# A change to a kernel

A Trainium2 kernel in raw Bass. Each change is traced through the code before it is run; then its result is given, and at the end why.

## The inputs

From the reference program:

~~~python
D_MODEL = 1024
BATCH = 1
SEQ = 256
DEPTH = 2
D_A = 512
CONV_WIDTH = 3
H_B = 4
DK_B = 128
DV_B = 128
D_BK = H_B * DK_B
D_BV = H_B * DV_B
HGRN_CHUNK = 16
G_C = 4
GC_CH = 128
D_C = G_C * GC_CH
SGU_CHUNK = 128
D_FF = 2816
N_EXPERTS = 8
TOP_K = 2
D_FF_EXPERT = 2816
N_DENSE = (DEPTH + 1) // 2
N_MOE = DEPTH // 2
N_IN = 3 * D_A + 2 * D_BK + 2 * D_BV + 2 * D_C + 3 * D_MODEL
EPS = 1e-6
LB_FLOOR = 1e-30
kernel_name = "hybrid_conv_hgrn2_gmlp_moe_adaln"
_drawn_inputs = setup_inputs
def setup_inputs(seed: int = 0) -> dict:
    key = jax.random.key(seed)
    ks = jax.random.split(key, 32)
    f32 = jnp.float32
    def nrm(k, shape, scale):
        return jax.random.normal(k, shape, f32) * scale
    return {
        "x": nrm(ks[0], (BATCH, SEQ, D_MODEL), 1.0),
        "c": nrm(ks[1], (BATCH, D_MODEL), 1.0),
        "ada_w": nrm(ks[2], (DEPTH, D_MODEL, 6 * D_MODEL), D_MODEL ** -0.5),
        "ada_b": nrm(ks[3], (DEPTH, 6 * D_MODEL), 0.02),
        "norm_mix_w": 1.0 + nrm(ks[4], (DEPTH, D_MODEL), 0.02),
        "norm_ffn_w": 1.0 + nrm(ks[5], (DEPTH, D_MODEL), 0.02),
        "w_in": nrm(ks[6], (DEPTH, D_MODEL, N_IN), D_MODEL ** -0.5),
        "conv_w": nrm(ks[7], (DEPTH, CONV_WIDTH, D_A), CONV_WIDTH ** -0.5),
        "hgrn_lb_logits": nrm(ks[8], (DEPTH, D_BK), 0.5),
        "hgrn_norm_w": 1.0 + nrm(ks[9], (DEPTH, D_BV), 0.02),
        "sgu_norm_w": 1.0 + nrm(ks[10], (DEPTH, D_C), 0.02),
        "sgu_w": nrm(ks[11], (DEPTH, G_C, SGU_CHUNK, SGU_CHUNK), SGU_CHUNK ** -0.5),
        "sgu_b": 1.0 + nrm(ks[12], (DEPTH, G_C, SGU_CHUNK), 0.1),
        "w_br_a": nrm(ks[13], (DEPTH, D_A, D_MODEL), D_A ** -0.5),
        "w_br_b": nrm(ks[14], (DEPTH, D_BV, D_MODEL), D_BV ** -0.5),
        "w_br_c": nrm(ks[15], (DEPTH, D_C, D_MODEL), D_C ** -0.5),
        "w_o": nrm(ks[16], (DEPTH, D_MODEL, D_MODEL), D_MODEL ** -0.5),
        "ffn_w1": nrm(ks[17], (N_DENSE, D_MODEL, D_FF), D_MODEL ** -0.5),
        "ffn_w3": nrm(ks[18], (N_DENSE, D_MODEL, D_FF), D_MODEL ** -0.5),
        "ffn_w2": nrm(ks[19], (N_DENSE, D_FF, D_MODEL), D_FF ** -0.5),
        "moe_router_w": nrm(ks[20], (N_MOE, D_MODEL, N_EXPERTS), D_MODEL ** -0.5),
        "moe_router_b": nrm(ks[21], (N_MOE, N_EXPERTS), 0.01),
        "moe_w1": nrm(ks[22], (N_MOE, N_EXPERTS, D_MODEL, D_FF_EXPERT), D_MODEL ** -0.5),
        "moe_w3": nrm(ks[23], (N_MOE, N_EXPERTS, D_MODEL, D_FF_EXPERT), D_MODEL ** -0.5),
        "moe_w2": nrm(ks[24], (N_MOE, N_EXPERTS, D_FF_EXPERT, D_MODEL), D_FF_EXPERT ** -0.5),
        "final_norm_w": 1.0 + nrm(ks[25], (D_MODEL,), 0.02),
    }
def setup_inputs(seed=0):
    import zlib
    import numpy as np
    out = dict(_drawn_inputs(seed))
    spreads = {}
    factors = {'hgrn_lb_logits': 3.821,
     'hgrn_norm_w': 14.009,
     'sgu_norm_w': 17.71,
     'moe_router_b': 33.455,
     'final_norm_w': 7.944,
     'norm_ffn_w': 3.29}
    for name, (base, spread) in spreads.items():
        noise = np.random.default_rng([zlib.crc32(name.encode()), seed]).standard_normal(out[name].shape)
        drawn = base * np.exp(spread * noise) if base else spread * noise
        out[name] = __import__('jax').numpy.asarray(drawn.astype(out[name].dtype))
    for name, factor in factors.items():
        out[name] = (out[name] * factor).astype(out[name].dtype)
    return out
~~~

## The kernel

This version passes the check below. Parts that the changes do not touch are left out, as marked.

~~~python
from contextlib import ExitStack
import concourse.bass as bass
from concourse import mybir
P = 128
F32 = mybir.dt.float32
F32R = mybir.dt.float32r
I32 = mybir.dt.int32
U32 = mybir.dt.uint32
U8 = mybir.dt.uint8
ALU = mybir.AluOpType
ACT = mybir.ActivationFunctionType
AX_X = mybir.AxisListType.X
T = 256
TT = T // P
D = 1024
KD = D // P
HB = 4
FF = 2816
NF = FF // P
NE = 8
DEPTH = 2
# ... lines 22 to 36 left out
BRANCHES = ["a", "c", "b"]
ADA_B, LB_ROW, NA_ROWS = 0, 96, 104
NMIX, NFFN, CONV, HNW, SNW, NB_ROWS = 0, 16, 32, 56, 64, 72
PIECE = 1024
GROUPS = [list(range(4 * g, min(4 * g + 4, NF))) for g in range(-(-NF // 4))]
HID_PIECES = [8 if len(g) == 4 else 4 for g in GROUPS]
HID = sum(HID_PIECES)
NPC = HID + NF
RAW = 11
SPL = 6
AHEAD = SPL - 1
assert NPC % RAW == 0 and NPC % SPL == 0 and NPC % 3 == 0
NADA = 6 * DEPTH
START = [(s, h, p) for h in range(2) for s in (1, 0) for p in range(4)]
DIRECT = [(1, 0, 2), (0, 0, 2)]
PRODUCTS = [piece for piece in START if piece not in DIRECT]
START_GROUPS = HEAD_GROUPS[:2]
START_UNITS = [(0, g, j) for g in START_GROUPS for j in range(2)]
ADA_ORDER = [0, 1, 2, 3, 4, 5, 6, 7, 11, 8, 9, 10]
FFN_ADA = [5, 6, 7]
# ... lines 57 to 63 stand in the diff
assert sum(FFN_TAKE) == KD * len(FFN_ADA)
FFN_SUMS = {next(p for p in range(NF // 2) if sum(FFN_TAKE[:p + 1]) >= KD * (n + 1)) + 1: s
            for n, s in enumerate(FFN_ADA)}
G_END = [sum(HID_PIECES[:g + 1]) for g in range(len(GROUPS))]
G_W1 = [G_END[g] - HID_PIECES[g] // 2 for g in range(len(GROUPS))]
GATHER_AT = HID + 8
LAST_TURN = 2
def unit_plan():
    plan = [("c", "D")] + [(("x", j), "A") for j in range(4)] + [(("vec", 0), "A")]
    for l in range(DEPTH):
        for g in HEAD_GROUPS:
            plan += [((l, g, j), "A" if g in ("f", "ab", "ac", "i", "u") else "D") for j in range(2)]
            if l == 0 and g == "q":
                plan += [(("wt", 0), "D"), (("wt", 1), "D")]
        for b in BRANCHES:
            plan += [((l, "gate" + b, j), "A") for j in range(4)]
            plan += [((l, "y" + b, j), "D") for j in range(4)]
        plan += [((l, "wo", j), "D") for j in range(4)]
        if l == 0:
            plan += [(("ffn", j), "D") for j in range(NF)] + [(("mod", s), "D") for s in DOWN_ADA]
    plan += [("logits", "D"), ("rank", "D")]
    plan += [(("htok", j), "A") for j in range(4)] + [(("xtok", j), "A") for j in range(4)]
    plan += [(("g2", j), "A") for j in range(2)]
    return plan
def event_plan():
    plan = []
    for l in range(DEPTH):
        if l == 0:
            plan += [((0, "norm1"), "A"), (("half", 0), "D"), (("half", 1), "D")]
        else:
# ... lines 94 to 101 stand in the diff
    plan += [("gather0", "tokens")]
    return plan
UNITS = unit_plan()
EVENTS = event_plan()
UNIT_AT = {k: n for n, (k, _) in enumerate(UNITS)}
EVENT_AT = {k: n for n, (k, _) in enumerate(EVENTS)}
def unit_signals():
    used = direct = 0
    signal = {}
    for key, _ in UNITS:
        kind = key[1] if len(key) == 3 and isinstance(key, tuple) else key[0]
        if kind in START_GROUPS and key[0] == 0:
            used += 1
            signal[key] = ("used", used, used)
        elif kind in ("i", "v", "ffn"):
            used += 4 if key[-1] % 2 == 0 else 0
            signal[key] = ("used", used, used)
        elif kind in HEAD_GROUPS or kind in ("gatea", "gateb", "gatec", "wo", "ya", "yb", "yc"):
            used += 1 if kind[0] == "y" else 2
# ... lines 121 to 129 stand in the diff
def dense_pieces():
    sections = iter(ADA_ORDER)
    out = []
    def section():
        s = next(sections)
        return [(("ada", k), "ada_w", s // 6, k * P, (s % 6) * D, PIECE) for k in range(KD)]
    section(), section()
    for h in range(2):
        for piece in START:
            s, half, p = piece
            if half == h:
                kind = ("mod", DIRECT.index(piece)) if piece in DIRECT else ("start", PRODUCTS.index(piece))
                out.append((kind, "ada_w", 0, 2 * p * P, s * D + 512 * h, 512))
        if h:
            out += [("split", "w_in", 0, h * 512, COLS[g] + 256 * j, 256) for g in START_GROUPS for j in range(2)]
    for l in range(DEPTH):
# ... lines 146 to 160 left out
        for b in BRANCHES:
            gates = [("split", "w_in", l, q * 512, GATE0[b] + 256 * j, 256) for j in range(4) for q in range(2)]
            ada = section() if b != BRANCHES[0] else []
            for q, gate in enumerate(gates):
                out += [gate] + ada[q:q + 1]
            out += [("split", "w_br_" + b, l, 0, 256 * j, 256) for j in range(4)]
        out += [("split", "w_o", l, q * 512, 256 * j, 256) for j in range(4) for q in range(2)]
        if l == 0:
            ada = sum((section() for _ in FFN_ADA), [])
            for pair in range(NF // 2):
                out += [("split", w, 0, q * 512, 256 * pair, 256) for w in ("ffn_w1", "ffn_w3") for q in range(2)]
                out += ada[:FFN_TAKE[pair]]
                ada = ada[FFN_TAKE[pair]:]
            assert not ada
            ada = sum((section() for _ in DOWN_ADA), [])
            for f in range(NF):
                out += [("split", "ffn_w2", 0, f * P, 0, PIECE)] + ada[:DOWN_TAKE[f]]
                ada = ada[DOWN_TAKE[f]:]
    assert next(sections, None) is None
# ... lines 180 to 182 left out
SPLIT_POS = [pos for pos, p in enumerate(PIECES) if p[0] == "split"]
ADA_POS = [pos for pos, p in enumerate(PIECES) if p[0][0] in ("ada", "start")]
MOD_POS = [pos for pos, p in enumerate(PIECES) if p[0][0] == "mod"]
# ... lines 186 to 188 left out
ADA_DONE = {s: START_ADA + KD * n for n, s in enumerate(s for s in ADA_ORDER if s != 1)}
ZERO_AT = {SPLIT_POS[NSPLIT - 4 * (3 * len(BRANCHES) + 2) + 8 + 2 * n]: b for n, b in enumerate(ZERO_BLOCKS)}
FFN_END = SIGNAL["ffn", NF - 1][2]
assert len(SPLIT_POS) == NSPLIT and len(ADA_POS) == NADA * KD - len(DIRECT)
def emptied(plan, upto, who):
    return sum(1 for _, w in plan[:upto + 1] if w == who)
def program(nc, x, c, ada_w, ada_b, norm_mix_w, norm_ffn_w, w_in, conv_w, lb_logits, hgrn_norm_w,
# ... lines 196 to 198 left out
    with ExitStack() as ctx:
# ... lines 200 to 207 left out
        raw = sb("raw", [P, RAW, PIECE])
# ... lines 209 to 213 left out
        hidE = sb("hidE", [P, 2, NF, CAP], F32R)
        xE = sb("xE", [P, 2, KD, CAP], F32R)
        sb("spare", [P, max(3 * KD * T - 2 * (NF + KD) * CAP, 0) + 2])
        adacc = sb("adacc", [P, D])
        xT = sb("xT", [P, KD, T])
        sig = sb("sig", [P, 4, 512])
        with ExitStack() as ffn:
            hid_hi = ffn.enter_context(nc.sbuf_tensor("hid_hi", [P, NF + 2, T], F32R))
            hid_16 = ffn.enter_context(nc.sbuf_tensor("hid_16", [P, 16, T], F32R))
        work = sb("work", [P, 10, 1024])
# ... lines 224 to 228 left out
        mod = sb("mod", [P, DEPTH, 48])
        wm = sb("wm", [P, DEPTH, 2, KD])
        cact = sb("cact", [P, KD])
        lbs = sb("lbs", [P, DEPTH, 3, HB])
        ident = sb("ident", [P, P])
        ones = sb("ones", [P, P])
# ... lines 235 to 258 left out
        FB, KB, QB, GB, QT, KT, ITOK, AB, AC, AH = (work[:, j, :] for j in range(10))
        VTOK, UB, GS, YB, OSQ, OSD = AB, AC, KB, FB, KT, QT
        hid_lo = [hid_16[:, f, :] for f in range(16)] \
            + [yS[:, f // HB, f % HB, :] for f in range(NF - 16)]
# ... lines 263 to 267 left out
        def whole(n):
            return work[:, (0, 1, 2, 6)[n], :]
        htok = work[:, 0:2, :]
        oacc = work[:, 4:6, :]
        ye = work[:, 6, :]
        scf = sc[:, :, :, :].rearrange("p a b c -> p (a b c)")
# ... lines 274 to 279 stand in the diff
        fwbc = adacc[:, :]
        xrow1 = work[:, 9, :]
        yg = work[:, 0:4, :]
        xrows = nc.dram_tensor("token_rows", (XROWS, D), F32, kind="Internal").ap()
        yrows = nc.dram_tensor("expert_rows", (YROWS, D), F32, kind="Internal").ap()
        s_small = sem("small_loaded")
        s_x = sem("x_loaded")
        s_more = sem("later_small_loaded")
        s_fw = sem("finalw_loaded")
# ... lines 289 to 295 left out
        s_afree = sem("ada_products")
# ... lines 297 to 309 left out
        s_ev = sem("event_ready")
        s_eA = sem("act_event_emptied")
        s_eD = sem("dve_event_emptied")
# ... lines 313 to 348 left out
        s_raw = [sem(f"piece{i}_loaded") for i in range(RAW)]
# ... lines 350 to 382 left out
        def _(sp):
# ... lines 384 to 389 left out
            def released(pos):
                use = PIECES[pos][0]
                if use == "split":
                    sp.wait_ge(s_lo, ordinal[pos] + 1)
                elif use[0] in ("ada", "start"):
                    sp.wait_ge(s_afree, ada_n[pos] + 1)
                else:
                    sp.wait_ge(s_mpc, use[1] + 1)
            for pos, (_, name, l, row, col, cols) in enumerate(PIECES):
# ... lines 399 to 402 left out
                sp.dma_start(raw[:, pos % RAW, :].rearrange("p (k n) -> p k n", k=k), src) \
                    .then_inc(s_raw[pos % RAW], 16)
# ... lines 405 to 428 left out
            def load_piece(n, k, src):
                slot = (RAW0 + n) % RAW
                sp.dma_start(raw[:, slot, :].rearrange("p (k n) -> p k n", k=k), src).then_inc(s_raw[slot], 16)
            def first_pieces(i, e):
                for n, (k, src) in enumerate(item_sources(e)[:RAW]):
                    sp.lower_ap(src)
                    sp.wait_ge(s_lo, (i - 1) * NPC + (NSPLIT + NPC - RAW + n + 1))
                    load_piece(n, k, src)
            def other_pieces(i, e):
                for n, (k, src) in list(enumerate(item_sources(e)))[RAW:]:
                    sp.lower_ap(src)
                    sp.wait_ge(s_lo, i * NPC + (NSPLIT + n - RAW + 1))
                    load_piece(n, k, src)
            for n, (k, src) in enumerate(item_sources(0)[:RAW]):
                released(RAW0 - RAW + n)
# ... lines 444 to 460 left out
        def _(pool):
# ... lines 462 to 467 left out
            pool.memset(ones[:, :], 1.0).then_inc(s_const, 1)
# ... lines 469 to 485 left out
            pool.wait_ge(s_ev, EVENT_AT[(0, "o")] + 1)
            pool.memset(sc[:, :, :, :], 0.0).then_inc(s_sc, 1)
            pool.wait_ge(s_ev, EVENT_AT["down1"] + 1)
            pool.memset(work[:, 4:6, :], 0.0).then_inc(s_cleared, 1)
            pool.wait_ge(s_ev, EVENT_AT[(1, "o")] + 1)
            pool.memset(sc[:, :, :, :], 0.0).then_inc(s_zero, 1)
            pool.wait_ge(s_zero, 1)
            pool.wait_ge(s_fill, 16 * len(ZERO_BLOCKS))
            pool.dma_start(yrows[YROWS - 1:YROWS, :], scf[0:1, 0:D]).then_inc(s_yst, 16)
            pool.memset(stored[:, :], 0.0).then_inc(s_ye, 1)
            pool.wait_ge(s_ev, EVENT_AT[("ada", 10)] + 1)
            pool.dma_start(fwbc, final_norm_w.rearrange("(a d) -> a d", a=1).to_broadcast([P, D])).then_inc(s_fw, 16)
            pool.wait_ge(s_idx, 1)
            pool.wait_ge(s_uA, emptied(UNITS, UNIT_AT[("htok", 3)], "A"))
            for k in range(2):
                for tt in range(TT):
                    pool.indirect_dma_start(xrows, bass.IndirectOffsetOnAxis(rowi[:, 0, 2 * k + tt:2 * k + tt + 1], 0),
                                            htok[:, tt, :], None).then_inc(s_xst, 16)
            pool.wait_ge(s_xst, 64)
# ... lines 505 to 515 left out
            pool.tensor_tensor(stored[:, :], ones[:, 0:1], ones[:, 0:1], ALU.add).then_inc(s_allst, 1)
# ... lines 517 to 523 left out
        def _(pe):
            units, events, pieces = [0], [0], [0]
            def open_unit(key):
                n = units[0]
                assert UNITS[n][0] == key, (key, UNITS[n])
                if n >= 4:
                    who = UNITS[n - 4][1]
                    pe.wait_ge(s_uA if who == "A" else s_uD, emptied(UNITS, n - 4, who))
                units[0] += 1
                return psU[n % 4]
            def open_event(key):
                n = events[0]
                assert EVENTS[n][0] == key, (key, EVENTS[n])
                if n >= 2:
                    who = EVENTS[n - 2][1]
                    pe.wait_ge(s_eA if who == "A" else s_eD, emptied(EVENTS, n - 2, who))
                events[0] += 1
                return psA[2 * (n % 2)], psA[2 * (n % 2) + 1]
            def mm(o, a, b, start, stop):
                return pe.matmul(o, a, b, start=start, stop=stop, skip_group_check=True)
# ... lines 544 to 549 left out
            def tile(o, w, k, cols, first, end, x=None):
                for wp, hp in PASSES:
                    last = mm(o, w[wp][:, cols:cols + P], (x or hS)[:, hp, k, :], first and (wp, hp) == PASSES[0],
                              end and (wp, hp) == PASSES[-1])
                return last
            def project(key, chunk=None):
                for j in range(2):
                    bank = open_unit(key(j))
# ... lines 558 to 567 left out
            def project_rows(key):
                banks = [open_unit(key(tt)) for tt in range(TT)]
                for q in range(4):
                    w = next_split()
                    for tt in range(TT):
                        for kk in range(2):
                            for wp, hp in ((0, 0), (1, 0), (0, 1)):
                                last = mm(banks[tt][:, :], hS[:, hp, 2 * q + kk, tt * P:(tt + 1) * P],
# ... lines 576 to 580 left out
            def stat_pair(bank, count, j):
                pe.wait_ge(s_sq, 4 * (count - 2) + j + 1)
                for k in range(2):
                    last = mm(bank[:, 0:T], ones[:, :], sig[:, j, k * T:(k + 1) * T], j == 0 and k == 0,
                              j == 3 and k == 1)
                if j == 3:
                    last.then_inc(s_ev, 1)
                return last
# ... lines 589 to 599 stand in the diff
                pos = MOD_POS[n]
                bank = psA[2 * (EVENT_AT["half", h] % 2) + 1 - s]
                pe.wait_ge(s_uD, emptied(UNITS, UNIT_AT["c"], "D"))
                pe.wait_ge(s_raw[pos % RAW], 16 * (pos // RAW + 1))
                for kk in range(2):
                    for m in range(4):
                        last = mm(bank[:, m:m + 1], raw[:, pos % RAW, (4 * kk + m) * P:(4 * kk + m + 1) * P],
                                  cact[:, 2 * p + kk:2 * p + kk + 1], kk == 0 and m == 0, False)
                last.then_inc(s_mpc, 1)
            def half_section(s, h):
                acc = ada1 if s else adacc
                bank = psA[2 * (EVENT_AT["half", h] % 2) + 1 - s]
                first = (s, h) not in [piece[:2] for piece in DIRECT]
                pe.wait_ge(s_afree, max(i for i, piece in enumerate(PRODUCTS) if piece[:2] == (s, h)) + 1)
                for m in range(4):
                    last = mm(bank[:, m:m + 1], acc[:, (4 * h + m) * P:(4 * h + m + 1) * P], ones[:, 0:1],
                              first, m == 3)
                    first = False
                last.then_inc(s_half if s else s_ev, 1)
            def row_factors(bank):
                pe.wait_ge(s_rdiag, 1)
                for tt in range(TT):
                    last = mm(bank[:, tt * P:(tt + 1) * P], factor[:, tt, :], ident[:, :], tt == 0, tt == TT - 1)
                last.then_inc(s_ev, 1)
            def start_units():
                keys = [(0, g, j) for g in START_GROUPS for j in range(2)]
                banks = []
                for n, key in enumerate(keys):
                    banks.append(open_unit(key))
                    pe.wait_ge(s_whole[n], 16)
                    for m in range(2):
                        for k in range(4):
                            if n == 0 and m == 0 and k % 2 == 0:
                                pe.wait_ge(s_hf, k // 2 + 1)
                            mm(banks[n][:, m * T:(m + 1) * T], whole(n)[:, k * 256 + m * P:k * 256 + (m + 1) * P],
                               merged[:, k, :], m == 0 and k == 0, False)
                    if n == 2:
                        open_event(("half", 1))
# ... lines 638 to 647 left out
            def level(l, j):
# ... lines 649 to 652 left out
                banks = open_event((l, "lev", j))
                ks, qs = (KB, QB) if j == 0 else (KT, QT)
                for tt in range(TT if j < NLEV - 1 else 1):
                    for h in range(HB):
                        s0 = h * T + tt * P
                        t0 = s0 if j < NLEV - 1 else h * T + P
                        last = mm(banks[tt][:, h * P:(h + 1) * P], ks[:, s0:s0 + P], qs[:, t0:t0 + P], True, True)
                last.then_inc(s_ev, 1)
            def sgu_mix(l):
# ... lines 662 to 668 left out
                last.then_inc(s_ev, 1)
            def attend(l):
                pe.wait_ge(s_eD, emptied(EVENTS, EVENT_AT[(l, "lev", NLEV - 1)], "D"))
                pe.wait_ge(s_uA, emptied(UNITS, UNIT_AT[(l, "i", 1)], "A"))
                banks = open_event((l, "o"))
                for h in range(HB):
# ... lines 675 to 677 left out
                    mm(o[:, col:col + P], v0, sc[:, 0, h, :], True, True)
                    mm(o[:, col + P:col + T], v0, sc[:, 2, h, :], True, False)
                    last = mm(o[:, col + P:col + T], v1, sc[:, 1, h, :], False, True)
                last.then_inc(s_ev, 1)
            def head_stat(l):
                pe.wait_ge(s_osq, l + 1)
                banks = open_event((l, "ostat"))
                for j in range(2):
                    last = mm(banks[j][:, :], ones[:, :], OSQ[:, j * 512:(j + 1) * 512], True, True)
                last.then_inc(s_ev, 1)
            def mixer(l):
                if l == 0:
                    bank, _ = open_event((0, "norm1"))
                    open_event(("half", 0))
# ... lines 692 to 718 left out
                for n, b in enumerate(BRANCHES):
                    for gg in range(2):
                        for _ in project(lambda j: (l, "gate" + b, 2 * gg + j)):
                            pass
                    for j in range(4):
                        bank = open_unit((l, "y" + b, j))
                        if j == 0:
                            pe.wait_ge(s_yl, 3 * l + n + 1)
                        w = next_split()
                        for m in range(2):
                            for k in range(4):
# ... lines 730 to 741 stand in the diff
                    for q in range(2):
                        w = next_split()
                        for m in range(2):
                            for kk in range(4):
                                if j == 0 and m == 0:
                                    chunk_m(4 * q + kk)
                                last = tile(bank[:, m * T:(m + 1) * T], w, 4 * q + kk, kk * 256 + m * P,
# ... lines 749 to 755 stand in the diff
                    for which in range(2):
                        for q in range(2):
                            w = next_split()
                            for m in range(2):
                                for kk in range(4):
# ... lines 761 to 766 left out
                    if pair in FFN_SUMS:
                        ada_sum(FFN_SUMS[pair])
                for key in ("down0", "down1"):
                    banks = open_event(key)
# ... lines 771 to 774 left out
                def down(f, w, ms):
                    for m in ms:
                        for wp, hp in PASSES:
                            last = mm(four[m // 2][:, (m % 2) * T:(m % 2 + 1) * T], w[wp][:, m * P:(m + 1) * P],
                                      hid_lo[f] if hp else hid_hi[:, f, :], f == 0 and m % 2 == 0 and (wp, hp) == (0, 0),
                                      f == NF - 1 and (wp, hp) == PASSES[-1])
                    return last
                for f in range(BANKWISE):
# ... lines 783 to 790 stand in the diff
                    if j == 3:
                        stat, _ = open_event((1, "norm1"))
                        stat_pair(stat, 3, 0)
                    for f, w in zip(range(BANKWISE, NF), ws):
                        if j == 3:
                            down(f, w, (6,))
                            last = down(f, w, (7,))
                            last.then_inc(s_used if f < NF - 1 else s_ev, 1)
                        else:
                            last = down(f, w, (2 * j, 2 * j + 1))
                    if j < 3:
                        last.then_inc(s_dn if j % 2 == 0 else s_ev, 1)
# ... lines 803 to 808 stand in the diff
                    bank = open_unit(("wt", l))
                    for g in range(HB):
                        last = pe.transpose(bank[:, g * P:(g + 1) * P], wrow[:, l, g, :], ident[:, :])
                    last.then_inc(s_unit, 1)
            pe.wait_ge(s_const, 2)
            pe.wait_ge(s_c, 16)
            pe.transpose(open_unit("c")[:, 0:KD], stackC[0:KD, :], ident[0:KD, 0:KD]).then_inc(s_unit, 1)
            pe.wait_ge(s_x, 16)
            for j in range(4):
                bank = open_unit(("x", j))
# ... lines 819 to 824 left out
            bank = open_unit(("vec", 0))
# ... lines 826 to 831 left out
            bank = open_unit("logits")
            for tt in range(TT):
                for k in range(KD):
                    if tt == 0:
                        pe.wait_ge(s_hh, 3 * KD // 2 + k // 2 + 1)
                    last = mm(bank[:, tt * NE:(tt + 1) * NE], merged[:, k, tt * P:(tt + 1) * P], rtw[:, k, :],
# ... lines 838 to 840 left out
            bank = open_unit("rank")
            mm(bank[:, 0:NE], tri[:, :], route[:, 0, 0:NE], True, True)
            mm(bank[:, NE:2 * NE], ones[:, :], route[:, 0, 0:NE], True, False)
            mm(bank[:, NE:2 * NE], tri[:, :], route[:, 0, NE:2 * NE], False, True)
            mm(bank[:, 2 * NE:3 * NE], ones[:, :], route[:, 0, 0:NE], True, False)
            mm(bank[:, 2 * NE:3 * NE], ones[:, :], route[:, 0, NE:2 * NE], False, True).then_inc(s_unit, 1)
            for key, src in (("htok", merged), ("xtok", xT)):
                for j in range(4):
                    bank = open_unit((key, j))
# ... lines 850 to 855 left out
            for j in range(2):
                bank = open_unit(("g2", j))
                for m in range(4):
                    last = mm(bank[:, m * P:(m + 1) * P], g2col[:, (4 * j + m) * P:(4 * j + m + 1) * P], ident[:, :], True, True)
                last.then_inc(s_unit, 1)
            def gather(banks):
                for m in range(KD):
                    for tt in range(TT):
                        last = mm(banks[m // 4][:, (m % 4) * CAP:(m % 4 + 1) * CAP], htok[:, tt, m * P:(m + 1) * P],
# ... lines 865 to 880 left out
            pe.wait_ge(s_uA, emptied(UNITS, UNIT_AT[("htok", 3)], "A"))
            gather(open_event("gather0")).then_inc(s_ev, 1)
            assert (units[0], events[0], pieces[0]) == (len(UNITS), len(EVENTS), NSPLIT)
            pe.wait_ge(s_uA, emptied(UNITS, len(UNITS), "A"))
# ... lines 885 to 940 left out
        def _(act):
# ... lines 942 to 947 left out
            def high_parts(upto):
                for n in range(split_now[0], min(upto, NSPLIT)):
                    pos = SPLIT_POS[n]
                    act.wait_ge(s_raw[pos % RAW], 16 * (pos // RAW + 1))
                    if n >= SPL:
                        act.wait_ge(s_used, n - SPL + 1)
                    copy(split[:, n % SPL, 0, :], raw[:, pos % RAW, :]).then_inc(s_hi, 1)
                split_now[0] = max(split_now[0], min(upto, NSPLIT))
            def unit(key):
                kind, count, used = SIGNAL[key]
# ... lines 958 to 964 left out
                act.wait_ge(s_used if kind == "used" else s_unit, count)
                return psU[UNIT_AT[key] % 4]
            def event(key):
                n = EVENT_AT[key]
                act.wait_ge(s_ev, n + 1)
# ... lines 970 to 977 left out
            act.activation(cact[:, :], unit("c")[:, 0:KD], ACT.Sigmoid).then_inc(s_cact, 1)
# ... lines 979 to 988 left out
            def start_norm():
                std(vst[:, 2:4], vst[:, 0:2], D).then_inc(s_rms, 1)
                bank, _ = event((0, "norm1"))
                copy(rstd[:, :], bank[:, 0:T]).then_inc(s_eA, 1)
                for h in range(2):
                    high_parts(h)
                    act.wait_ge(s_eD, emptied(EVENTS, EVENT_AT["half", h], "D"))
# ... lines 996 to 1006 left out
            def norm(l, second):
                used = SIGNAL[l, "wo", 3][2] if second else FFN_END + NF if l else 0
# ... lines 1009 to 1011 left out
                for j in range(4):
# ... lines 1013 to 1017 left out
                    elif l:
                        act.wait_ge(s_eD, emptied(EVENTS, EVENT_AT[f"down{j // 2}"], "D"))
                    act.activation(sig[:, j, :], xT[:, 2 * j:2 * j + 2, :].rearrange("p a b -> p (a b)"),
                                   ACT.Square).then_inc(s_sq, 1)
                bank, _ = event((l, "norm2" if second else "norm1"))
                std(rstd[:, :], bank[:, 0:T], D).then_inc(s_eA, 1)
                high_parts(used + (SPL if second else 4))
                for k in range(KD):
                    act.wait_ge(s_xr, KD * (2 * l + second) + k + 1)
# ... lines 1027 to 1034 left out
            def mixer(l):
# ... lines 1036 to 1039 left out
                for g in HEAD_GROUPS:
                    for j in range(2):
# ... lines 1042 to 1044 left out
                        if g == "f":
                            act.activation(half(FB, j), bank[:, :], ACT.Sigmoid)
                            act.activation(half(KB, j), bank[:, :], ACT.Sigmoid, scale=-1.0).then_inc(s_uA, 1)
# ... lines 1048 to 1096 left out
            def item_high(i, n):
                pos = RAW0 + n
                act.wait_ge(s_raw[pos % RAW], i * (16 * NPC // RAW) + 16 * (pos // RAW + 1))
                act.wait_ge(s_used, i * NPC + (USED0 + n - SPL + 1))
                copy(split[:, (NSPLIT + n) % SPL, 0, :], raw[:, pos % RAW, :]).then_inc(s_hi, 1)
# ... lines 1102 to 1105 left out
            act.activation(prob[:, 2:4], cur[:, 0:2], ACT.Sigmoid, scale=-1.0).then_inc(s_prob, 1)
# ... lines 1107 to 1145 left out
            for tt in range(TT):
                act.wait_ge(s_add, 2 * tt + 2)
                act.activation(work[:, 8 + tt, :], oacc[:, tt, :], ACT.Square, accum_out=vst[:, tt:tt + 1]).then_inc(s_a, 1)
# ... lines 1149 to 1152 left out
        def _(dve):
# ... lines 1154 to 1160 left out
            def low_parts(upto):
                for n in range(split_now[0], min(upto, NSPLIT)):
                    dve.wait_ge(s_hi, n + 1)
                    TTN(split[:, n % SPL, 1, :], raw[:, SPLIT_POS[n] % RAW, :],
                        split[:, n % SPL, 0, :].bitcast(F32), ALU.subtract).then_inc(s_lo, 1)
                split_now[0] = max(split_now[0], min(upto, NSPLIT))
            def unit(key):
                kind, count, used = SIGNAL[key]
                upto = used + (2 if key in START_UNITS else AHEAD - 1)
                if used:
                    low_parts(upto)
                dve.wait_ge(s_used if kind == "used" else s_unit, count)
# ... lines 1173 to 1177 left out
            def event(key):
                n = EVENT_AT[key]
                dve.wait_ge(s_ev, n + 1)
                return psA[2 * (n % 2)], psA[2 * (n % 2) + 1]
            TTN, TS, STT = dve.tensor_tensor, dve.tensor_scalar, dve.scalar_tensor_tensor
            BV = NA_ROWS
            link(dve.memset(eps[:, :], EPS))
            link(dve.memset(work[:, 4:6, :], 0.0))
            link(dve.memset(items[:, :], 0.0))
            dve.wait_ge(s_const, 9)
            xor = work[:, 0, 0:P].bitcast(I32)
            above = work[:, 1, 0:P]
# ... lines 1190 to 1192 left out
            for j in range(8):
                link(STT(work[:, 2, j * P:(j + 1) * P], xor, float(2 ** j), above, ALU.is_ge, ALU.mult))
            link(dve.tensor_copy(masks[:, 0, :], ident[:, :]))
            settle()
            for j in range(1, 8):
                a = work[:, 2, (j - 1) * P:j * P]
                ins = TTN(masks[:, j, :], a, work[:, 2, j * P:(j + 1) * P], ALU.subtract)
# ... lines 1200 to 1203 left out
            TTN(cact[:, :], cact[:, :], unit("c")[:, 0:KD], ALU.mult).then_inc(s_uD, 1)
# ... lines 1205 to 1207 left out
            def lower_bounds():
                dve.wait_ge(s_cact, 2)
                dve.wait_ge(s_rows, 1)
                link(TS(lbs[:, 1, 0, :], lbs[:, 1, 0, :], 0.0, 1.0, ALU.max, ALU.min))
                settle()
                link(TS(lbs[:, 1, 1, :], lbs[:, 1, 0, :], -1.0, 1.0, ALU.mult, ALU.add))
                link(TS(lbs[:, 1, 2, :], lbs[:, 1, 0, :], LB_FLOOR, None, ALU.max))
                settle()
            def product(s, k):
# ... lines 1217 to 1232 stand in the diff
                bank = unit(("mod", s)) if unit_sum else event(("ada", s))[0]
                dst = mod[:, l, 8 * part:8 * part + 8]
                TTN(dst, bank[:, 0:KD], vecs[:, ADA_B + 8 * s:ADA_B + 8 * s + 8],
                    ALU.add).then_inc(s_uD if unit_sum else s_eD, 1)
                if part in (1, 4):
                    second = part // 4
                    if unit_sum:
                        unit_done(("mod", s))
                    else:
                        dve.wait_ge(s_eD, emptied(EVENTS, EVENT_AT[("ada", s)], "D"))
                    w = BV + (NFFN if second else NMIX) + KD * l
                    STT(wm[:, l, second, :], dst, 1.0, vecs[:, w:w + KD], ALU.add, ALU.mult).then_inc(s_mod, 1)
            def sum_squares(l):
                dve.wait_ge(s_sq, 8 * l + 2)
                link(TTN(sig[:, 0, :], sig[:, 0, :], sig[:, 1, :], ALU.add))
                dve.wait_ge(s_sq, 8 * l + 3)
                settle()
                link(TTN(sig[:, 0, :], sig[:, 0, :], sig[:, 2, :], ALU.add))
                settle()
                TTN(sig[:, 0, 0:T], sig[:, 0, 0:T], sig[:, 0, T:2 * T], ALU.add).then_inc(s_sqsum, 1)
# ... lines 1253 to 1260 stand in the diff
                    STT(merged[:, k, :], xT[:, k, :], wm[:, l, second, k:k + 1], rstd[:, :], ALU.mult,
                        ALU.mult).then_inc(s_xr, 1)
                    if k in (3, 5, 7) and (l, second) != (1, 1):
                        norm_low(l, second, k - 3)
                if (l, second) != (1, 1):
                    norm_low(l, second, KD - 2)
            def start_products(ns):
                for n in ns:
                    s, h, p = PRODUCTS[n]
                    pos = ADA_POS[n]
                    acc = (ada1 if s else adacc[:, :])[:, 512 * h:512 * (h + 1)]
                    dve.wait_ge(s_raw[pos % RAW], 16 * (pos // RAW + 1))
                    for kk in range(2):
                        src, by = raw[:, pos % RAW, 512 * kk:512 * (kk + 1)], cact[:, 2 * p + kk:2 * p + kk + 1]
                        if (p, kk) == (0, 0):
                            link(TS(acc, src, by, None, ALU.mult))
                        elif kk == 0:
                            dve.wait_ge(s_afree, n)
                            link(STT(acc, src, by, acc, ALU.mult, ALU.add))
                        else:
                            settle()
                            STT(acc, src, by, acc, ALU.mult, ALU.add).then_inc(s_afree, 1)
            def modulate_half(s, h):
                if s:
                    dve.wait_ge(s_half, h + 1)
                    bank = psA[2 * (EVENT_AT["half", h] % 2)]
                else:
                    bank = event(("half", h))[1]
                dst = mod[:, 0, 8 * s + 4 * h:8 * s + 4 * h + 4]
                TTN(dst, bank[:, 0:4], vecs[:, ADA_B + 8 * s + 4 * h:ADA_B + 8 * s + 4 * h + 4], ALU.add).then_inc(s_v if s else s_eD, 1)
                if s:
# ... lines 1292 to 1294 left out
                    STT(wm[:, 0, 0, 4 * h:4 * h + 4], dst, 1.0, vecs[:, w:w + 4], ALU.add, ALU.mult).then_inc(s_mod, 1)
            def start_chunks(h):
                dve.wait_ge(s_mod, h + 1)
                for k in range(4 * h, 4 * h + 4):
                    STT(merged[:, k, :], xT[:, k, :], wm[:, 0, 0, k:k + 1], rstd[:, :], ALU.mult,
                        ALU.mult).then_inc(s_xr, 1)
            def start_norm():
# ... lines 1302 to 1309 left out
                link(TS(factor[:, 0, :], ones[:, :], vst[:, 4:5], None, ALU.mult))
                settle()
                TS(factor[:, 1, :], ones[:, :], vst[:, 5:6], None, ALU.mult).then_inc(s_rdiag, 1)
                start_products([5])
                modulate_half(1, 0)
                dve.wait_ge(s_eA, emptied(EVENTS, EVENT_AT[(0, "norm1")], "A"))
# ... lines 1316 to 1330 left out
            def norm_low(l, second, first):
                dve.wait_ge(s_hh, 4 * (2 * l + second) + first // 2 + 1)
                dve.wait_ge(s_xr, KD * (2 * l + second) + first + 2)
                for k in (first, first + 1):
                    sh = 24 * second + k
                    ins = STT(hS[:, 1, k, :], merged[:, k, :], mod[:, l, sh:sh + 1], hS[:, 0, k, :].bitcast(F32),
                              ALU.add, ALU.subtract)
# ... lines 1338 to 1343 left out
            def prepare(l, j):
                h = 2 ** (j - 1)
                F, G, q, k, qt, kt = (b.rearrange("p (n c h) -> p n c h", c=2, h=h) for b in (FB, GB, QB, KB, QT, KT))
                if j > 1:
                    dve.wait_ge(s_ev, EVENT_AT[(l, "lev", j - 1)] + 1)
# ... lines 1349 to 1366 left out
            def keep_scores(l, j):
# ... lines 1368 to 1370 left out
                else:
                    dve.wait_ge(s_eD, emptied(EVENTS, EVENT_AT[(l, "lev", j - 1)], "D"))
# ... lines 1373 to 1383 left out
            SIG0 = [0, 4 + NF]
            def turn_gating():
                for l in range(DEPTH):
                    bank = unit(("wt", l))
                    for g in range(HB):
                        ins = TTN(wT[:, l, g, :], bank[:, g * P:(g + 1) * P], tri[:, :], ALU.mult)
                    ins.then_inc(s_uD, 1)
# ... lines 1391 to 1396 stand in the diff
                    start_norm()
                    low_parts(4)
                settle()
                link(dve.memset(GB, 1.0))
                for h in range(HB):
                    if h % 2 == 0:
                        lows_beside((l, "f", h // 2))
                    dve.wait_ge(s_uA, emptied(UNITS, UNIT_AT[(l, "f", h // 2)], "A"))
                    o = slice(h * T, (h + 1) * T)
                    link(TS(FB[:, o], FB[:, o], lbs[:, l, 1, h:h + 1], lbs[:, l, 2, h:h + 1], ALU.mult, ALU.add))
                    link(TS(KB[:, o], KB[:, o], lbs[:, l, 1, h:h + 1], None, ALU.mult))
# ... lines 1408 to 1420 left out
                for j in range(2):
                    bank = unit((l, "ah", j))
                    dve.wait_ge(s_uA, emptied(UNITS, UNIT_AT[(l, "ac", j)], "A"))
# ... lines 1424 to 1429 left out
                for cc in range(4):
                    link(TS(y[:, cc, :], z[:, cc, :], vecs[:, cw + cc:cw + cc + 1], None, ALU.mult))
                for back in (1, 2):
                    settle()
                    for cc in range(4):
                        w = cw + 4 * back + cc
                        link(STT(y[:, cc, back:T], z[:, cc, 0:T - back], vecs[:, w:w + 1], y[:, cc, back:T],
                                 ALU.mult, ALU.add))
# ... lines 1438 to 1445 left out
                for j in range(2):
# ... lines 1447 to 1452 left out
                    TS(half(VTOK, j), bank[:, :], vst[:, 4 + j:5 + j], None, ALU.mult).then_inc(s_uD, 1)
# ... lines 1454 to 1466 left out
                dve.wait_ge(s_eD, emptied(EVENTS, EVENT_AT[(l, "sgu")], "D"))
                dve.wait_ge(s_uA, emptied(UNITS, UNIT_AT[(l, "u", 1)], "A"))
# ... lines 1469 to 1478 left out
                dve.wait_ge(s_eA, emptied(EVENTS, EVENT_AT[(l, "ostat")], "A"))
# ... lines 1480 to 1487 left out
                dve.wait_ge(s_eD, emptied(EVENTS, EVENT_AT[(l, "o")], "D"))
                unit_done((l, "g", 1))
                for h in range(HB):
                    w = BV + HNW + HB * l + h
                    o = slice(h * T, (h + 1) * T)
                    ins = STT(YB[:, o], YB[:, o], vecs[:, w:w + 1], GS[:, o], ALU.mult, ALU.mult)
# ... lines 1494 to 1505 left out
                for n, b in enumerate(BRANCHES):
# ... lines 1507 to 1510 left out
                    for j in range(4):
                        bank = unit((l, "y" + b, j))
                        dve.wait_ge(s_uA, emptied(UNITS, UNIT_AT[(l, "gate" + b, j)], "A"))
# ... lines 1514 to 1516 left out
                        else:
                            TTN(sig[:, j, :], sig[:, j, :], bank[:, :], ALU.mult).then_inc(s_uD, 1)
                            unit_done((l, "y" + b, j))
                            if n == 2:
                                dve.wait_ge(s_mg, 8 * l + j + 1)
                            TTN(m, m, sig[:, j, :], ALU.add).then_inc(s_mg, 1)
                            if n == 2 and j:
# ... lines 1524 to 1532 stand in the diff
                    for m in range(2):
                        ch = 2 * j + m
                        ins = STT(xT[:, ch, :], bank[:, m * T:(m + 1) * T], mod[:, l, 16 + ch:17 + ch], xT[:, ch, :],
                                  ALU.mult, ALU.add)
                        if m:
# ... lines 1538 to 1550 left out
            for f in range(NF):
                bank = unit(("ffn", f))
                if f == NF - 2:
                    modulate(FFN_ADA[-1])
# ... lines 1555 to 1558 left out
                if f % 2:
                    pair = f // 2
                    for _ in range(FFN_TAKE[pair]):
                        if done % KD == 0 and done:
                            modulate(FFN_ADA[done // KD - 1])
                        product(FFN_ADA[done // KD], done % KD)
                        done += 1
            ffn_low(NF - 1)
            done = 0
            for f in range(NF):
                low_parts(FFN_END + f + 1)
# ... lines 1570 to 1576 stand in the diff
                for m in range(4):
                    if m == 0:
                        dve.wait_ge(s_dn, e + 1)
                        banks = [psA[2 * (EVENT_AT[f"down{e}"] % 2) + b] for b in range(2)]
                    elif m == 2:
                        event(f"down{e}")
                    ch = 4 * e + m
                    ins = STT(xT[:, ch, :], banks[m // 2][:, (m % 2) * T:(m % 2 + 1) * T],
                              mod[:, 0, 40 + ch:41 + ch], xT[:, ch, :], ALU.mult, ALU.add)
# ... lines 1586 to 1593 left out
            dve.wait_ge(s_eD, emptied(EVENTS, EVENT_AT["down1"], "D"))
            mixer(1)
            def item_low(i, n):
                dve.wait_ge(s_hi, i * NPC + (NSPLIT + n + 1))
                slot = (NSPLIT + n) % SPL
                TTN(split[:, slot, 1, :], raw[:, (RAW0 + n) % RAW, :], split[:, slot, 0, :].bitcast(F32),
                    ALU.subtract).then_inc(s_lo, 1)
            for ch in range(KD):
                ins = TS(g2col[:, ch * P:(ch + 1) * P], ones[:, :], mod[:, 1, 40 + ch:41 + ch], None, ALU.mult)
# ... lines 1603 to 1610 left out
            TTN(pair(LG), bank[:, 0:2 * NE].rearrange("p (t e) -> p t e", t=TT),
                rtb[:, :].rearrange("p (a e) -> p a e", a=1).to_broadcast([P, TT, NE]), ALU.add).then_inc(s_uD, 1)
# ... lines 1613 to 1622 left out
            for tt in range(TT):
                for row, k in ((ONE, 0), (TWO, 1)):
                    link(TS(route[:, row, tt * NE:(tt + 1) * NE], iota8,
                            route[:, IDX, tt * NE + k:tt * NE + k + 1], None, ALU.is_equal))
            settle()
            TTN(route[:, SEL, :], route[:, ONE, :], route[:, TWO, :], ALU.add).then_inc(s_rt, 1)
# ... lines 1629 to 1705 left out
            def last_gates(tt):
# ... lines 1707 to 1711 left out
                TTN(sel[:, 1, tt, :], sel[:, 1, tt, :], sel[:, 0, tt, :], ALU.add).then_inc(s_lastg, 1)
# ... lines 1713 to 1722 left out
            dve.wait_ge(s_uA, emptied(UNITS, len(UNITS), "A"))
# ... lines 1724 to 1775 left out
            for j in range(4):
                dve.wait_ge(s_sct, j + 1)
                o = oacc[:, j // 2, (j % 2) * 512:(j % 2 + 1) * 512]
                TTN(o, o, psU[j][:, :], ALU.add).then_inc(s_add, 1)
# ... lines 1780 to 1804 left out
~~~

## The check

Each version is built for the chip and then run in the instruction-level simulator with its race detector on. The run must end, and the outputs must be finite and agree with the reference within bounds. A version can fail by a data race, a semaphore race, a deadlock, NaN or inf, wrong values, a read of memory that it has not written, or a refusal by the build. The simulator fills memory that was never written with NaN and refuses most reads of bytes that still belong to an earlier tile.

## Change 1, to the kernel above

~~~diff
--- before.py
+++ after.py
@@ -57,7 +57,6 @@
 DOWN_ADA = [11]
 LAST_ROWS = 3
 BANKWISE = NF - LAST_ROWS
-MOD_AT = 18
 DOWN_TAKE = [int(f % 2 == 0 and f < 2 * KD) for f in range(NF)]
 assert sum(DOWN_TAKE) == KD * len(DOWN_ADA)
 FFN_TAKE = [3, 3, 2] * 3 + [0, 0]
@@ -94,8 +93,8 @@
             plan += [((1, "norm1"), "A")]
         plan += [((l, "lev", j), "D") for j in range(NLEV)]
         plan += [((l, "sgu"), "D"), ((l, "o"), "D"), ((l, "ostat"), "A")]
-        plan += [(("ada", 6 * l + s), "D") for s in (2, 3, 4)]
-        plan += [((l, "norm2"), "A")]
+        plan += [(("ada", 6 * l + s), "D") for s in (2, 4)]
+        plan += [((l, "norm2"), "A"), (("ada", 6 * l + 3), "D")]
         if l == 0:
             plan += [(("ada", s), "D") for s in FFN_ADA]
             plan += [("down0", "D"), ("down1", "D")]
@@ -121,9 +120,8 @@
             signal[key] = ("used", used, used)
         else:
             direct += 1
-            used += MOD_AT if kind == "mod" else 0
+            used += NF if kind == "mod" else 0
             signal[key] = ("direct", direct, used)
-            used += NF - MOD_AT if kind == "mod" else 0
     return signal, used
 SIGNAL, NSPLIT = unit_signals()
 USED0 = NSPLIT
@@ -274,6 +272,7 @@
         gwT = scf[:, 0:T]
         sel = scf[:, 2 * T:2 * T + 4 * CAP].rearrange("p (a t s) -> p a t s", a=2, t=TT)
         ada1 = work[:, 9, :]
+        scale_acc = work[:, 3, :]
         factor = work[:, 3, 0:T].rearrange("p (t m) -> p t m", t=TT)
         g2bc = work[:, 7, :]
         g2col = work[:, 8, :]
@@ -589,11 +588,13 @@
             def stat_sum(bank, l):
                 pe.wait_ge(s_sqsum, l + 1)
                 mm(bank[:, 0:T], ones[:, :], sig[:, 0, 0:T], True, False)
-            def ada_sum(s):
+            def ada_sum(s, bank=None):
                 pe.wait_ge(s_afree, ADA_DONE[s])
-                bank = open_unit(("mod", s)) if s in DOWN_ADA else open_event(("ada", s))[0]
+                if bank is None:
+                    bank = open_unit(("mod", s)) if s in DOWN_ADA else open_event(("ada", s))[0]
+                acc = scale_acc if s % 6 == 4 else adacc
                 for k in range(KD):
-                    last = mm(bank[:, k:k + 1], adacc[:, k * P:(k + 1) * P], ones[:, 0:1], True, True)
+                    last = mm(bank[:, k:k + 1], acc[:, k * P:(k + 1) * P], ones[:, 0:1], True, True)
                 last.then_inc(s_unit if s in DOWN_ADA else s_ev, 1)
             def direct_piece(n):
                 s, h, p = DIRECT[n]
@@ -730,12 +731,12 @@
                                 last = tile(bank[:, m * T:(m + 1) * T], w, k, k * 256 + m * P,
                                             m == 0 and k == 0, k == 3, yS)
                         last.then_inc(s_used, 1)
-                    if n < 2:
-                        ada_sum(6 * l + 2 + n)
+                    if n == 0:
+                        ada_sum(6 * l + 2)
                 def chunk_m(k):
                     if k % 2 == 0:
                         pe.wait_ge(s_ml, 4 * l + k // 2 + 1)
-                ada_sum(6 * l + 4)
+                scale, _ = open_event(("ada", 6 * l + 4))
                 stat, _ = open_event((l, "norm2"))
                 for j in range(4):
                     bank = open_unit((l, "wo", j))
@@ -749,7 +750,9 @@
                                             q == 0 and m == 0 and kk == 0, q == 1 and kk == 3)
                         last.then_inc(s_used, 1)
                 stat_sum(stat, l)
+                ada_sum(6 * l + 4, scale)
                 stat_pair(stat, 2 * l + 2, 3)
+                ada_sum(6 * l + 3)
             def dense_ffn():
                 for pair in range(NF // 2):
                     banks = [open_unit(("ffn", 2 * pair + m)) for m in range(2)]
@@ -783,8 +786,6 @@
                     pe.wait_ge(s_flo, f + 1)
                     w = next_split()
                     down(f, w, range(KD)).then_inc(s_used, 1)
-                    if f == MOD_AT - 1:
-                        ada_sum(DOWN_ADA[0])
                 pe.wait_ge(s_flo, NF)
                 ws = [next_split() for _ in range(BANKWISE, NF)]
                 for j in range(4):
@@ -803,6 +804,7 @@
                 stat_pair(stat, 3, 1).then_inc(s_used, 1)
                 for jj in range(2, 4):
                     stat_pair(stat, 3, jj)
+                ada_sum(DOWN_ADA[0])
             def turn_gating():
                 pe.wait_ge(s_more, 16 * len(more_small))
                 for l in range(DEPTH):
@@ -1217,16 +1219,17 @@
                 n = ADA_DONE[s] - KD + k
                 pos = ADA_POS[n]
                 dve.wait_ge(s_raw[pos % RAW], 16 * (pos // RAW + 1))
+                acc = scale_acc if s % 6 == 4 else adacc[:, :]
                 if k == 0:
-                    if s > 1:
-                        last = [t for t in ADA_ORDER if t != 1]
+                    if s > 1 and s % 6 != 4:
+                        last = [t for t in ADA_ORDER if t != 1 and t % 6 != 4]
                         last = last[last.index(s) - 1]
                         dve.wait_ge(*((s_unit, SIGNAL["mod", last][1]) if last in DOWN_ADA else
                                       (s_ev, EVENT_AT[("ada", last) if last else ("half", 1)] + 1)))
-                    TS(adacc[:, :], raw[:, pos % RAW, :], cact[:, 0:1], None, ALU.mult).then_inc(s_afree, 1)
+                    TS(acc, raw[:, pos % RAW, :], cact[:, 0:1], None, ALU.mult).then_inc(s_afree, 1)
                 else:
                     dve.wait_ge(s_afree, n)
-                    STT(adacc[:, :], raw[:, pos % RAW, :], cact[:, k:k + 1], adacc[:, :], ALU.mult, ALU.add).then_inc(s_afree, 1)
+                    STT(acc, raw[:, pos % RAW, :], cact[:, k:k + 1], acc, ALU.mult, ALU.add).then_inc(s_afree, 1)
             def modulate(s):
                 l, part = s // 6, s % 6
                 unit_sum = s in DOWN_ADA
@@ -1253,8 +1256,11 @@
             def norm(l, second):
                 if second:
                     low_parts(SIGNAL[l, "wo", 3][2] + AHEAD)
+                    modulate(6 * l + 4)
                 dve.wait_ge(s_eA, emptied(EVENTS, EVENT_AT[(l, "norm2" if second else "norm1")], "A"))
                 link(dve.reciprocal(rstd[:, :], rstd[:, :]))
+                if second:
+                    modulate(6 * l + 3)
                 dve.wait_ge(s_mod, 2 * l + 2 + second)
                 settle()
                 for k in range(KD):
@@ -1391,6 +1397,7 @@
             def mixer(l):
                 if l:
                     norm(l, 0)
+                    modulate(DOWN_ADA[0])
                     for k in range(4):
                         product(6 * l + 2, k)
                 else:
@@ -1524,9 +1531,8 @@
                                 merged_low(j - 1)
                             if n == 2 and j == 3:
                                 merged_low(3)
-                    if n < 2:
-                        modulate(6 * l + 2 + n)
-                modulate(6 * l + 4)
+                    if n == 0:
+                        modulate(6 * l + 2)
                 dve.wait_ge(s_eD, emptied(EVENTS, EVENT_AT[("ada", 6 * l + 2)], "D"))
                 for j in range(4):
                     bank = unit((l, "wo", j))
@@ -1570,7 +1576,6 @@
                 for _ in range(DOWN_TAKE[f]):
                     product(DOWN_ADA[0], done)
                     done += 1
-            modulate(DOWN_ADA[0])
             dve.wait_ge(s_eD, emptied(EVENTS, EVENT_AT[("ada", 5)], "D"))
             low_parts(FFN_END + NF + SPL - LAST_ROWS)
             for e in range(2):
~~~

### Trace

1. The hunks in order.
- Constants: `MOD_AT` goes.
- `event_plan`: each layer has `ada 2, ada 4, norm2, ada 3` in place of `ada 2, 3, 4, norm2`.
- `unit_signals`: `mod` now adds all of `NF` to `used` before its own entry.
- `scale_acc = work[:, 3, :]` is new.
- PE `ada_sum` takes an optional bank and picks `scale_acc` when `s % 6 == 4`.
- PE `mixer`: section 3's sum leaves branch 1. The event for section 4 is opened before `norm2`, its sum runs after `stat_sum`, and section 3's sum comes last.
- PE `dense_ffn`: section 11's sum moves to the end.
- DVE `product`: accumulator choice and its first-write wait.
- DVE `norm` and `mixer`: `modulate` calls moved, section 11 now after `norm(1, 0)`.

2. Event order. PE opens `ada 4`, then `norm2`, then `ada 3`, and increments `s_ev` by `ada_sum(6*l+4, scale)`, by `stat_pair(stat, ..., 3)` at `j == 3`, and by `ada_sum(6*l+3)`. The intervening `stat_sum` has no increment. The order of increments equals the plan, so `EVENT_AT[...] + 1` stays a correct count for each.

3. Could the moved sums deadlock over psA? With ostat at index n, the others are ada2 n+1, ada4 n+2, norm2 n+3, ada3 n+4. Opening ada4 needs ostat emptied by ACT. Norm2 needs ada2 emptied, and DVE does `modulate(6 * l + 2)` in branch 0. Ada3 needs ada4 emptied, which is `modulate(6 * l + 4)` in DVE `norm`, placed before the wait for norm2's `s_eA`. DVE then takes the reciprocal and calls `modulate(6*l+3)`, which waits for the last sum. PE reaches that sum without needing anything later of DVE. No cycle appears here. The banks differ too: ada4 and norm2 have opposite parity, and ada3 reuses ada4's pair only after `s_eD`.

4. `s_mod` counts. The two halves give 2. Section 4 gives 3, and `2*0 + 2 + 1 = 3`. Section 7 gives 4, needed by `norm(1,0)`. Section 10 gives 5, needed by `norm(1,1)`. The counts agree. `modulate(3)` precedes the chunk writes on DVE's queue. ACT's printed wait on `s_xr` covers those writes and so the shift before them; the read itself is in lines left out.

5. Section 11. `unit(("mod", 11))` now carries `used = FFN_END + NF`, so DVE does `low_parts(FFN_END + NF + 4)`. ACT in `norm(1, 0)` does `high_parts(used + 4)` with the same `used`, so the needed `s_hi` arrives. The last split n = FFN_END+NF+3 needs `s_used` at FFN_END+NF-2, which the down columns supply. PE sums 11 after its last stat pair. DVE calls `modulate(11)` after `norm(1, 0)` and before `product(8, 0)`. That product waits for `s_unit` at the `mod` count, so `adacc` is not overwritten early by DVE.

6. `product` first-write waits. The filtered list is 0, 2, 3, 5, 6, 7, 11, 8, 9. Section 3 waits for event ada2. Section 5 waits for event ada3, so PE has finished with `adacc`. Section 9 waits for ada8. These close the DVE writes of `adacc`. The chain on one accumulator uses `dve.wait_ge(s_afree, n)` at k > 0, so each STT sees its predecessor.

7. Is `work[:, 3, :]` free while section 4 accumulates? It is GB, also rows 12 to 15 of `hid_hi`, because the `ffn` stack closes before `work` is allocated: 24 + 16 rows of 1 KiB are exactly the 40 KiB of `work`. GB's visible use is the scan and level preparation, before the branches, with the remaining users in unseen lines. PE's level matmuls read KB, QB, KT and QT. The piece order puts section 4 in the last branch. The dense FFN writes `hid_hi` only after `ffn` units that PE issues after the sum, and the Trainium skill's TensorE page says matmuls start and complete in program order. Nothing printed contradicts this placement.

8. Who else touches `adacc`? `fwbc = adacc[:, :]`, written by Pool:
`pool.wait_ge(s_ev, EVENT_AT[("ada", 10)] + 1)` then `pool.dma_start(fwbc, final_norm_w...)`.
Formerly event ada10 was the last sum out of `adacc`. Now section 10 is in `scale_acc`, and section 9 still lies in `adacc`. Its sum `ada_sum(6 * l + 3)` comes two events later: ada10, norm2, ada9.

9. Does anything else hold that DMA until ada9 is read? Pool's last waits before the one for ada10 are `(1, "o")`, `s_zero` and `s_fill`. The first two come before the branches. `s_fill` counts zero-block fills, keyed by `ZERO_AT` to split positions in layer 1's stretch of pieces, all issued for mixer pieces that precede or accompany `wo`. A fill's completion says nothing of a PE read after the last `wo` tile. No wait names event ada9.

10. Timeline in layer 1. PE finishes `ada_sum(10, scale)` and `s_ev` reaches EVENT_AT ada10 + 1. Pool's DMA starts writing all 128 partitions × 4 KiB of `adacc`. PE goes on to `stat_pair(stat, 4, 3)`, which waits for ACT's `s_sq`, then opens ada9, which waits for DVE to empty ada10, and only then reads `adacc[:, k*P:(k+1)*P]` for eight k. The DMA has neither a happens-before nor a happens-after edge to those matmuls. By the DMA page its fixed cost is about 2 us, so values might even be final-norm weights by then. The unordered pair exists on every schedule. The product writes of section 9 are ordered before the DMA, since section 10's `s_afree` count is beyond section 9's.

11. Weighing. Layer 0 has no such DMA, and its moved waits close. The first certain fault is in layer 1: Pool's write of `fwbc` against PE's read of section 9 in the same bytes. Wrong shift values in the second layer-1 norm could follow, but the race detector should report the unordered accesses first. The forecast is a data race on `adacc`.

Verdict before the run: it fails with a data race (chance of passing: 4 in 100).

### Result

The version failed with a data race.

~~~text
RaceCondition: Single-core race (core 0)
READ(adacc) without proper synchronization with prior op WRITE(adacc) that updates finalw_loaded to 16, but this READ only waited on finalw_loaded >= 0. The prior op is SDMA packets on SWDGE queue 0 (qPoolDynamic) engines 0,1,2,3,4,5,6,7,8,9,10,11,12,13,14,15 (#1 on engine 0).
Prior Instruction I-1818 :  PL DMACopy wait:S[event_ready]>=39 out=[dt.float32@adacc_set:[[1024, 128], [1, 1024]]] in=[dt.float32@in_final_norm_w_dram_set:[[0, 128], [1, 1024]]] queue=qPoolDynamic mode=Copy oob_is_err=True cce_op=AluOpType.bypass single_packet=False ant_dge_precooked=False  update:S[finalw_loaded]+=16
Current Instruction I-7872 :  PE Matmult wait:S[dve_event_emptied]>=34 out=[dt.float32@psA0_set:[[512, 128], [1, 1]]] in=[dt.float32@ones_set:[[128, 128], [1, 1]], dt.float32@adacc_set:[[1024, 128], [1, 128]]] start_tensor_calc=True stop_tensor_calc=True tile_size=(128, 128) tile_position=(0, 0) 
~~~

## Trying a fix

Step 8 found this fault. `I-1818` is Pool's DMA into `fwbc`, released by `event_ready>=39`, the ada 10 count; `I-7872` is PE's section 9 sum, behind `dve_event_emptied>=34`. Pool's wait must name event ada 9, now the last sum read from `adacc`.

~~~diff
--- before.py
+++ after.py
@@ -493,5 +493,5 @@
             pool.dma_start(yrows[YROWS - 1:YROWS, :], scf[0:1, 0:D]).then_inc(s_yst, 16)
             pool.memset(stored[:, :], 0.0).then_inc(s_ye, 1)
-            pool.wait_ge(s_ev, EVENT_AT[("ada", 10)] + 1)
+            pool.wait_ge(s_ev, EVENT_AT[("ada", 9)] + 1)
             pool.dma_start(fwbc, final_norm_w.rearrange("(a d) -> a d", a=1).to_broadcast([P, D])).then_inc(s_fw, 16)
             pool.wait_ge(s_idx, 1)
~~~

The new count arrives only with section 9's last matmul, after every earlier PE read of `adacc` and after the products that sum needed. PE reaches that matmul without Pool's later work, so no cycle appears. Only gather0 follows in the event plan. The remaining risk is a fault that this race hid, such as an unseen user of `work[:, 3, :]` or an unseen wait tied to section 9's or section 11's old place. Chance of passing: 80 in 100.

The patched version passed the check.

The run confirms that waiting for event ada 9 closes the race and that no second fault shows in the simulator; the patched version was not run on a chip. The patch cures the fault and adds only the order that `adacc` needs. Every hunk of the change stays. Given up is the overlap of the `fwbc` load with norm2's last statistics and section 9's sum.

## Why change 1 failed

The deciding rule is that a buffer may be overwritten from another queue only behind a wait that covers its last read. The message shows only that the two accesses are unordered: it names the DMA as the prior write because the DMA came first in that run. That the read must come first follows from the code, since section 9's sum needs its own products in `adacc`.

Before the change, event ada10 was the last sum out of `adacc` in layer 1, so Pool's single wait covered every earlier read.

The Trainium skill's PSUM page says that engine-attached updates fire on completion, so an increment on section 9's last matmul does mark the end of its reads. A chip is exposed too: the DMA can replace section 9's partial sums with final-norm weights before PE reads them, giving a wrong shift (not run).

The trace in hindsight. Step 8 decided it, by asking what event ada10 still promised about `adacc`; steps 9 and 10 looked for another edge and found none. Recounted: ada9 is two events after ada10; section 4's `s_mod` target is 3; the last low part asked for is n = FFN_END+NF+3, needing `s_used` FFN_END+NF-2; 24 + 16 KiB equals `work`. The patched version's pass answers, for the simulator, the doubts about deadlock, bank reuse and `s_mod`. Step 7 on GB's later users, step 4 on ACT's read of the shift and step 9's extent of the fills rested on left-out lines.

To carry over. When a change moves one accumulation to another buffer and reorders the reads, find every wait that used an old event to mean "the buffer is free", including waits on other queues that write it under another name, and check that the event still follows the last read.
